# A change to a kernel

A Trainium2 kernel in raw Bass for eight cores. Each change is traced through the code before it is run; then its result is given, and at the end why.

## The inputs

From the reference program:

~~~python
D_MODEL = 1024
BATCH = 8
SEQ = 2048
DEPTH = 4
N_MEM = 256
MLP_HIDDEN = 4 * D_MODEL
RMS_EPS = 1e-6
LN_EPS = 1e-5
MASK_VALUE = -1e30
MIN_FORGET = 1e-20
N_MIXERS = 3
LAYER_KINDS = tuple(i % N_MIXERS for i in range(DEPTH))
N_PER_KIND = tuple(LAYER_KINDS.count(k) for k in range(N_MIXERS))
HGRN_HEAD_DIM = 128
HGRN_HEADS = D_MODEL // HGRN_HEAD_DIM
HGRN_WIDTH = HGRN_HEADS * HGRN_HEAD_DIM
HGRN_CHUNK = 64
SWA_HEAD_DIM = 64
SWA_Q_HEADS = D_MODEL // SWA_HEAD_DIM
SWA_KV_HEADS = 2
SWA_GROUP = SWA_Q_HEADS // SWA_KV_HEADS
SWA_WINDOW = 128
SWA_BLOCK = SWA_WINDOW
SWA_Q_WIDTH = SWA_Q_HEADS * SWA_HEAD_DIM
SWA_KV_WIDTH = SWA_KV_HEADS * SWA_HEAD_DIM
ROPE_THETA = 10000.0
CONV_DIM = D_MODEL
CONV_WIDTH = 31
XA_HEADS = 4
XA_HEAD_DIM = 128
XA_WIDTH = XA_HEADS * XA_HEAD_DIM
A_IN = 4 * HGRN_WIDTH + XA_WIDTH
B_IN = SWA_Q_WIDTH + 2 * SWA_KV_WIDTH + XA_WIDTH
C_IN = 2 * CONV_DIM + XA_WIDTH
kernel_name = "hybrid_hgrn2_swa_conformer_trunk"
def setup_inputs(seed: int = 0) -> dict:
    key = jax.random.key(seed)
    ks = iter(jax.random.split(key, 64))
    def nrm(shape, scale):
        return scale * jax.random.normal(next(ks), shape, jnp.float32)
    def gain(shape):
        return 1.0 + 0.05 * jax.random.normal(next(ks), shape, jnp.float32)
    NA, NB, NC = N_PER_KIND
    res = 0.5
    offsets = jax.random.randint(next(ks), (BATCH, 1), 0, 4096, dtype=jnp.int32)
    positions = offsets + jnp.arange(SEQ, dtype=jnp.int32)[None, :]
    return {
        "x": nrm((BATCH, SEQ, D_MODEL), 1.0),
        "mem": nrm((BATCH, N_MEM, D_MODEL), 1.0),
        "positions": positions,
        "norm_mix_g": gain((DEPTH, D_MODEL)),
        "norm_mlp_g": gain((DEPTH, D_MODEL)),
        "mem_norm_g": gain((DEPTH, D_MODEL)),
        "xa_w_kv": nrm((DEPTH, D_MODEL, 2 * XA_WIDTH), D_MODEL ** -0.5),
        "xa_q_norm_g": gain((DEPTH, XA_HEAD_DIM)),
        "xa_k_norm_g": gain((DEPTH, XA_HEAD_DIM)),
        "mlp_w_up": nrm((DEPTH, D_MODEL, MLP_HIDDEN), D_MODEL ** -0.5),
        "mlp_w_down": nrm((DEPTH, MLP_HIDDEN, D_MODEL), res * MLP_HIDDEN ** -0.5),
        "hgrn_lb_logits": nrm((DEPTH, HGRN_WIDTH), 0.5),
        "a_w_in": nrm((NA, D_MODEL, A_IN), D_MODEL ** -0.5),
        "a_o_norm_g": gain((NA, HGRN_WIDTH)),
        "a_w_out": nrm((NA, HGRN_WIDTH + XA_WIDTH, D_MODEL), res * (HGRN_WIDTH + XA_WIDTH) ** -0.5),
        "b_w_in": nrm((NB, D_MODEL, B_IN), D_MODEL ** -0.5),
        "b_q_norm_g": gain((NB, SWA_HEAD_DIM)),
        "b_k_norm_g": gain((NB, SWA_HEAD_DIM)),
        "b_sinks": nrm((NB, SWA_Q_HEADS), 0.5),
        "b_w_out": nrm((NB, SWA_Q_WIDTH + XA_WIDTH, D_MODEL), res * (SWA_Q_WIDTH + XA_WIDTH) ** -0.5),
        "c_w_in": nrm((NC, D_MODEL, C_IN), D_MODEL ** -0.5),
        "c_conv_w": nrm((NC, CONV_WIDTH, CONV_DIM), CONV_WIDTH ** -0.5),
        "c_conv_b": nrm((NC, CONV_DIM), 0.02),
        "c_ln_g": gain((NC, CONV_DIM)),
        "c_ln_b": nrm((NC, CONV_DIM), 0.02),
        "c_w_out": nrm((NC, CONV_DIM + XA_WIDTH, D_MODEL), res * (CONV_DIM + XA_WIDTH) ** -0.5),
    }
~~~

## The kernel

This version passes the check below. Parts that the changes do not touch are left out, as marked.

~~~python
import contextlib
import math
import numpy as np
import concourse.bass as bass
import concourse.mybir as mybir
from concourse.bass_utils import run_bass_kernel_spmd
F32 = mybir.dt.float32
BF16 = mybir.dt.bfloat16
I32 = mybir.dt.int32
AF = mybir.ActivationFunctionType
ALU = mybir.AluOpType
D = 1024
# ... lines 13 to 81 left out
def pack_vecs(inp):
    vp = VecPack()
    for l in range(DEPTH):
        vp.add_feat("nmix%d" % l, inp["norm_mix_g"][l])
        vp.add_feat("nmlp%d" % l, inp["norm_mlp_g"][l])
        vp.add_feat("nmem%d" % l, inp["mem_norm_g"][l])
        vp.add_feat("xaq%d" % l, inp["xa_q_norm_g"][l])
        vp.add_feat("xak%d" % l, inp["xa_k_norm_g"][l])
        vp.add_feat("lbl%d" % l, inp["hgrn_lb_logits"][l])
    for i in range(2):
        vp.add_feat("aon%d" % i, inp["a_o_norm_g"][i])
    vp.add_feat("bq", np.tile(inp["b_q_norm_g"][0], 2))
    vp.add_feat("bk", np.tile(inp["b_k_norm_g"][0], 2))
    sk = np.asarray(inp["b_sinks"][0], np.float32)[HEAD_ORDER]
    vp.add("sink", np.tile(sk[None, :], (128, 1)))
    vp.add("cbp", np.repeat(np.asarray(inp["c_conv_b"][0], np.float32).reshape(64, 16).T, 8, axis=0))
    vp.add_feat("lng", inp["c_ln_g"][0])
    vp.add_feat("lnb", inp["c_ln_b"][0])
    return vp
# ... lines 101 to 110 left out
def layer_weights(inp, l):
# ... lines 112 to 126 left out
        win = w[:, np.concatenate(cols)]
        wo = np.asarray(inp["b_w_out"][idx])
        wout = wo[np.concatenate(hc + [np.arange(1024, 1536)])]
    else:
        w = np.asarray(inp["c_w_in"][idx])
        cols = []
        for c in range(8):
            cols.append(np.arange(c * 128, (c + 1) * 128))
            cols.append(np.arange(1024 + c * 128, 1024 + (c + 1) * 128))
        cols.append(np.arange(2048, 2560))
        win = w[:, np.concatenate(cols)]
        wout = inp["c_w_out"][idx]
    return {
        "win%d" % l: np.ascontiguousarray(win, dtype=np.float32),
        "wout%d" % l: np.ascontiguousarray(wout, dtype=np.float32),
        "wup%d" % l: np.ascontiguousarray(inp["mlp_w_up"][l], dtype=np.float32),
        "wdn%d" % l: np.ascontiguousarray(inp["mlp_w_down"][l], dtype=np.float32),
        "wkv%d" % l: np.ascontiguousarray(inp["xa_w_kv"][l], dtype=np.float32),
# ... lines 145 to 151 stand in the diff
          "lnsqD": "ln_dve", "lnmm": "ln_dve", "lnvar": "ln_dve", "lnsubD": "ln_dve", "lnmul": "ln_dve",
          "lnsqP": "ln_pool", "lnsubP": "ln_pool", "gE": "glu_act", "gL": "glu_act", "gS": "glu_act",
          "sden": "sden_dve", "srec": "sden_dve"}
class Signals:
    def __init__(self, nc, stack, known, order):
        self.order = {} if order is None else order
        self.nc = nc
        self.stack = stack
        self.known = known
        self.sem = {}
        self.total = {}
        self.value = {}
    def handle(self, name):
        name = SHARED.get(name, name)
        if name not in self.sem:
            self.sem[name] = self.stack.enter_context(self.nc.semaphore("s_" + name))
            self.total[name] = 0
        return self.sem[name]
    def up(self, name, key, by=1):
        s = self.handle(name)
        assert (name, key) not in self.value, (name, key)
        shared = SHARED.get(name, name)
        self.total[shared] += by
        self.value[name, key] = self.total[shared]
        self.order.setdefault((name, key), len(self.order))
        return s, by
    def at(self, name, key):
        return self.handle(name), 1 if self.known is None else self.known[name, key]
# ... lines 180 to 183 left out
    def wait_ge(self, sem, value):
        if sem is None or self.passed.get(sem.name, 0) >= value:
            return
        self.passed[sem.name] = value
        self.e.wait_ge(sem, value)
# ... lines 189 to 207 left out
def build_pass(vidx, nv, known, ended, order):
# ... lines 209 to 234 left out
    kxa = sbuf("kxa", [128, 4, 256], BF16)
    vxa = sbuf("vxa", [128, 2, 512], BF16)
    rmem = sbuf("rmem", [128, 256], F32)
    small = sbuf("small", [128, 112], F32)
# ... lines 239 to 241 left out
    ps = stack.enter_context(nc.psum_tensor("ps", [128, 8, 512], F32))
    sig = Signals(nc, stack, known, order)
    up, at = sig.up, sig.at
# ... lines 245 to 259 left out
    def mx(block, off, shape, dtype):
        o = (block * T * 2 + off) // 4
        assert o + words(shape, dtype) <= 12 * T // 2
        return shaped(mixw[:, o:o + words(shape, dtype)], shape, dtype)
    def V(name, j=0):
        c = vidx[name] + j
        return vec[:, c:c + 1]
# ... lines 267 to 279 left out
    def hold(b, name, key):
        before = emptied.get(b)
        emptied[b] = (name, key)
        return at(*before) if before else (None, 0)
# ... lines 284 to 329 left out
        for hp in range(4):
# ... lines 331 to 335 left out
        for _ in range(n):
# ... lines 337 to 366 left out
    def nm_bufs(w, g):
        if w == 0:
            return mx(0, 0, [8, GS], BF16), mx(4, 2048 * (g % 2), [GS], F32)
# ... lines 370 to 372 left out
    def nm_sqf(c):
        return mx(0, 2048 * c, [GS], F32)
    def nm_four(q):
        return mx(7, 2048 + 1024 * q, [GS], BF16)
    def nm_sqf_act(act, l, g, cs):
        for c in cs:
# ... lines 379 to 381 left out
            act.e.activation(nm_sqf(c), xT[:, c, gs(g)], AF.Square).then_inc(*up("nsqA", (l, 0, g, c)))
# ... lines 383 to 394 left out
    def nm_sq_act(act, l, w, g, cs=range(8)):
        sq, _ = nm_bufs(w, g)
        if nm_fours(l, w, g):
            nm_sqf_act(act, l, g, cs)
# ... lines 399 to 403 left out
        for c in cs:
            if c not in nm_pool(l, w):
                act.wait_ge(*x_ready(l, w, g, c))
                act.e.activation(sq[:, c, :], xT[:, c, gs(g)], AF.Square).then_inc(*up("nsqA", (l, w, g, c)))
    def nm_sq_pool(pool, l, w, g, cs=None):
        sq, _ = nm_bufs(w, g)
# ... lines 410 to 413 left out
        for c in cs or nm_pool(l, w):
            pool.wait_ge(*x_ready(l, w, g, c))
            pool.e.tensor_tensor(sq[:, c, :], xT[:, c, gs(g)], xT[:, c, gs(g)], ALU.mult).then_inc(
                *up("nsqP", (l, w, g, c)))
    def nm_pe(pe, l, w, g, b):
        sq, _ = nm_bufs(w, g)
        pe.wait_ge(*hold(b, "nLn", (l, w, g)))
# ... lines 421 to 424 left out
        else:
            for c in range(8):
                pe.wait_ge(*at("nsqP" if c in nm_pool(l, w) else "nsqA", (l, w, g, c)))
                ins = pe.e.matmul(ps[:, b, :], onesb, sq[:, c, :], start=c == 0, stop=c == 7)
# ... lines 429 to 432 left out
        _, rs = nm_bufs(w, g)
# ... lines 434 to 438 left out
        act.wait_ge(*at("nLn", (l, w, g)))
        act.e.activation(rs, rs, AF.Exp, scale=-0.5).then_inc(*up("nrs", (l, w, g)))
    def nm_h_dve(dve, l, w, g, cs=range(8)):
        _, rs = nm_bufs(w, g)
        dve.wait_ge(*at("nrs", (l, w, g)))
        for c in cs:
            dve.e.scalar_tensor_tensor(hT[:, c, gs(g)], xT[:, c, gs(g)], V(("nmlp%d" if w else "nmix%d") % l, c), rs,
                                       ALU.mult, ALU.mult).then_inc(*up("nh", (l, w, g, c)))
    def h_ready(l, w, g):
        return at("nh", (l, w, g, 7))
    def kv_bufs(l, hp=0):
        if l == 0:
            return (mx(5, 0, [8, 256], F32), mx(7, 0, [8, 256], BF16), mx(5, 0, [2, 256], F32), mx(5, 2048, [2, 256], BF16))
        return (sc(16384, [8, 256], F32), sc(24576, [8, 256], BF16), mx(2, 2048 * hp, [2, 256], F32),
                mx(3, 1024 * hp, [2, 256], BF16))
    def kv_load_sp(sp, l):
        mf, _, _, _ = kv_bufs(l)
# ... lines 456 to 476 stand in the diff
            ins = acc(pe, ps[:, b, hh * 256:(hh + 1) * 256],
                      [(wt[:, kc, hh * 128:(hh + 1) * 128], memn[:, kc, :]) for kc in range(8)])
        ins.then_inc(*up("pe_kvk", (l, hp)))
        wl.done(wi, "pe_kvk", (l, hp))
        kv_bank[l, hp] = (b, b2)
    kv_bank = {}
    def kv_ones_pe(pe, l, hp):
# ... lines 484 to 490 stand in the diff
        act.wait_ge(*at("pe_kvk", (l, hp)))
        act.e.activation(ksq, ps[:, kv_bank[l, hp][0], :].rearrange("p (a b) -> p a b", a=2), AF.Square).then_inc(
            *up("kvsq", (l, hp)))
    def kv_rs_act(act, l, hp):
        _, _, krs, _ = kv_bufs(l, hp)
        act.wait_ge(*at("pe_kvs", (l, hp)))
        if l == 0 and hp > 0:
            act.wait_ge(*at("kxa", (l, hp - 1)))
        act.e.activation(krs, ps[:, kv_bank[l, hp][1], :].rearrange("p (a b) -> p a b", a=2), AF.Ln, bias=CC(C_EPSR),
                         scale=1.0 / 128).then_inc(*up("kvLn", (l, hp)))
        act.wait_ge(*at("kvLn", (l, hp)))
        act.e.activation(krs, krs, AF.Exp, scale=-0.5).then_inc(*up("kvrs", (l, hp)))
    def kv_keys_dve(dve, l, hp):
        _, _, krs, _ = kv_bufs(l, hp)
        b, _ = kv_bank[l, hp]
        dve.wait_ge(*at("kvrs", (l, hp)))
# ... lines 507 to 519 stand in the diff
                      [(memn[:, kc, m * 128:(m + 1) * 128], wt[:, kc, :]) for kc in range(8)])
        ins.then_inc(*up("pe_kvv", (l, vp)))
        wl.done(wi, "pe_kvv", (l, vp))
        kv_bank[l, 2 + vp] = (b, b)
    def kv_values_act(act, l, vp):
        b, _ = kv_bank[l, 2 + vp]
# ... lines 526 to 539 stand in the diff
        act.e.activation(rmem[:], ps[:, b, 0:256], AF.Ln, bias=CC(C_EPSR), scale=1.0 / D).then_inc(*up("rmemLn", 0))
        act.wait_ge(*at("rmemLn", 0))
        act.e.activation(rmem[:], rmem[:], AF.Exp, scale=-0.5).then_inc(*up("rmem", 0))
    def xa_bufs(l, j):
        o = 24064 + 5120 * (j % 2) if KINDS[l] == 2 else 5120 * (j % 3)
        return sc(o, [GS], BF16), sc(o + 1024, [GS], F32), sc(o + 3072, [2, GS], BF16)
    def xa_banks(l, j):
        return (3, 4, 5, 4, 7) if KINDS[l] == 2 else (5 * (j % 2), 1, 2, 4, 1)
    def xa_P_pe(pe, l, j):
        g, h = divmod(j, 4)
        wi = W["xw", l][h // 2]
        b = xa_banks(l, j)[0]
        pe.wait_ge(*hold(b, "xq", (l, j)))
        pe.wait_ge(*landed(wi))
        proj(pe, b, wtile(wi), (h % 2) * 128, g).then_inc(*up("pe_xP", (l, j)))
        if g == 3 and h % 2 == 1:
            wl.done(wi, "pe_xP", (l, j))
    def xa_SS_pe(pe, l, j):
        sq, _, _ = xa_bufs(l, j)
        b = xa_banks(l, j)[1]
        pe.wait_ge(*hold(b, "xLn", (l, j)))
        pe.wait_ge(*at("xsq", (l, j)))
        acc(pe, ps[:, b, :], [(onesb, sq)]).then_inc(*up("pe_xSS", (l, j)))
    def xa_SC_pe(pe, l, j):
        g, h = divmod(j, 4)
        b = xa_banks(l, j)[2]
        pe.wait_ge(*hold(b, "xE", (l, j)))
        pe.wait_ge(*hold(b + 1, "xE", (l, j)))
        pe.wait_ge(*at("xq", (l, j)))
        if j == 0:
            pe.wait_ge(*at("kxa", (l, 1)))
        for m in range(2):
            ins = acc(pe, ps[:, b + m, :], [(kxa[:, h, m * 128:(m + 1) * 128], mt(8 + h, g))])
        ins.then_inc(*up("pe_xSC", (l, j)))
    def xa_PV_pe(pe, l, j):
        g, h = divmod(j, 4)
        _, _, ee = xa_bufs(l, j)
        _, _, _, bn, bd = xa_banks(l, j)
        pe.wait_ge(*hold(bd, "xLd", (l, j)))
# ... lines 579 to 585 stand in the diff
    def xa_sq_act(act, l, j):
        sq, _, _ = xa_bufs(l, j)
        act.wait_ge(*at("pe_xP", (l, j)))
        act.e.activation(sq, ps[:, xa_banks(l, j)[0], :], AF.Square).then_inc(*up("xsq", (l, j)))
    def xa_ln_act(act, l, j):
        _, rs, _ = xa_bufs(l, j)
        act.wait_ge(*at("pe_xSS", (l, j)))
        n = 2 if KINDS[l] == 2 else 3
        if j >= n:
            act.wait_ge(*at("xo", (l, j - n)))
        act.e.activation(rs, ps[:, xa_banks(l, j)[1], :], AF.Ln, bias=CC(C_EPSR), scale=1.0 / 128).then_inc(
            *up("xLn", (l, j)))
    def xa_ex_act(act, l, j):
        _, rs, _ = xa_bufs(l, j)
        act.wait_ge(*at("xLn", (l, j)))
        act.e.activation(rs, rs, AF.Exp, scale=-0.5).then_inc(*up("xrs", (l, j)))
    def xa_E_act(act, l, j):
        _, _, ee = xa_bufs(l, j)
# ... lines 604 to 607 left out
        _, rs, _ = xa_bufs(l, j)
# ... lines 609 to 612 left out
    def xa_q_dve(dve, l, j):
        g, h = divmod(j, 4)
        _, rs, _ = xa_bufs(l, j)
        dve.wait_ge(*at("xrs", (l, j)))
        dve.e.tensor_tensor(mt(8 + h, g), ps[:, xa_banks(l, j)[0], :], rs, ALU.mult).then_inc(*up("xq", (l, j)))
    def xa_o_dve(dve, l, j):
        g, h = divmod(j, 4)
        _, rs, _ = xa_bufs(l, j)
        dve.wait_ge(*at("xrd", (l, j)))
        dve.e.tensor_tensor(mt(8 + h, g), ps[:, xa_banks(l, j)[3], :], rs, ALU.mult).then_inc(*up("xo", (l, j)))
# ... lines 623 to 635 left out
    def opm_pe(pe, l, u, b):
        o, g = opm_unit(l, u)
        wi = W["ob", l][o // 2]
        pe.wait_ge(*hold(b, "opm", (l, u)))
# ... lines 640 to 658 left out
    def opx_pe(pe, l, g, o, b):
        wi = W["ws", l][o // 4]
        pe.wait_ge(*hold(b, "opx", (l, g, o)))
# ... lines 662 to 687 left out
    def up_pe(pe, l, hp, j, g):
        wi = W["up", l, hp][j // 2]
        b = next_bank()
        pe.wait_ge(*hold(b, "relu", (l, hp, j, g)))
# ... lines 692 to 698 left out
    def up_act(act, l, hp, j, g):
# ... lines 700 to 706 left out
        act.e.activation(hid(hp, j)[:, gs(g)], r, AF.Square).then_inc(*up("hid", (l, hp, j, g)))
    def dn_pe(pe, l, hp, o, g):
        wi = W["dn", l, hp][o // 2]
        b = next_bank()
        pe.wait_ge(*hold(b, "dnadd", (l, hp, o, g)))
# ... lines 712 to 730 left out
        for hp in range(4):
# ... lines 732 to 747 left out
        for hp in range(4):
# ... lines 749 to 767 left out
    def op_and_mlp_dve(dve, l):
# ... lines 769 to 775 left out
        for hp in range(4):
            if hp == 1 and l + 1 < DEPTH:
                kv_memn_dve(dve, l + 1)
# ... lines 779 to 816 left out
    rp_pos, rp_a1, rp_a2, rp_a3 = mx(4, 0, [GS], I32), mx(4, 2048, [GS], F32), mx(5, 0, [GS], F32), mx(5, 2048, [GS], F32)
# ... lines 818 to 823 left out
    def rope_dve(dve):
# ... lines 825 to 827 left out
        for g in range(NG):
# ... lines 829 to 831 left out
            dve.e.tensor_scalar(rp_a1, rp_a1, CC(C_INVF), None, ALU.mult).then_inc(*up("rpang", (g, 0)))
            for w in range(2):
# ... lines 834 to 836 left out
                dve.e.tensor_scalar(rp_a2, rp_a1, 1.0 / TWO_PI, MAGIC, ALU.mult, ALU.add).then_inc(*up("rpstep", (g, w, 0)))
# ... lines 838 to 842 left out
                dve.e.scalar_tensor_tensor(rp_a3, rp_a2, -C1, rp_a1, ALU.mult, ALU.add).then_inc(*up("rpstep", (g, w, 2)))
# ... lines 844 to 847 left out
                dve.e.scalar_tensor_tensor(rp_a3, rp_a2, -C2, rp_a3, ALU.mult, ALU.add).then_inc(*up("rpstep", (g, w, 3)))
# ... lines 849 to 853 left out
    def sink_act(act):
        act.e.activation(small[:, 64:80], vec[:, vidx["sink"]:vidx["sink"] + 16], AF.Exp).then_inc(*up("esink", 0))
    NU = 8 * NG
    def lb_act(act):
        e_ = small[:, 24:56].rearrange("p (l c) -> p l c", l=4)
        for ll in range(4):
            act.e.activation(e_[:, ll, :], vec[:, vidx["lbl%d" % ll]:vidx["lbl%d" % ll] + 8], AF.Exp).then_inc(*up("lbexp", ll))
    def lb_dve(dve):
        e_ = small[:, 24:56].rearrange("p (l c) -> p l c", l=4)
        tot, lb, oml = small[:, 56:64], small[:, 8:16], small[:, 16:24]
# ... lines 864 to 872 left out
        dve.e.tensor_tensor(lb, lb, tot, ALU.mult).then_inc(*up("lbs", 4))
        dve.wait_ge(*at("lbs", 4))
        dve.e.tensor_scalar(oml, lb, -1.0, 1.0, ALU.mult, ALU.add).then_inc(*up("lbs", 5))
        dve.e.tensor_scalar(small[:, 96:104], lb, -1.0, 1e-20, ALU.mult, ALU.add).then_inc(*up("lbs", 6))
    def hg_FG(k):
        return mx(8, 4096 * (k % 3), [2, GS], F32)
    def hg_LF(k):
        return mx(11, 2048 * (k % 2), [GS], F32)
# ... lines 881 to 887 left out
    def hg_H(k):
        o = 14464 + 7168 * (k % 2)
        return {"qq": sc(o, [2, GS], BF16), "r1": sc(o, [GS], F32), "kk": sc(o + 2048, [4, 256], BF16),
                "am": sc(o + 2048, [4, 128], BF16), "k2t": sc(o + 4096, [4, 128], BF16), "sq": sc(o + 4096, [GS], BF16),
# ... lines 892 to 896 left out
    BF_, BG_, BQ_, BV_, BA_, BK_, BO_, BT_ = range(8)
    def hg_pe(pe, l):
        fill = iter(range(8))
        for i in range(NU + 3):
            if i < NU:
# ... lines 902 to 904 left out
                pe.wait_ge(*hold(BF_, "hE1", (l, i)))
                if h == 0:
                    proj_behind_norm(pe, BF_, wf, 0, l, 0, g)
                else:
                    proj(pe, BF_, wf, 0, g)
                if l == 0 and i < 3:
                    nm_pe(pe, 0, 0, i + 1, BO_)
            else:
                opm_pe(pe, l, next(fill), BF_)
            if i >= 3:
                hg_o_pe(pe, l, i - 3)
            if i < NU:
                pe.wait_ge(*hold(BG_, "hsgt", (l, i)))
                proj(pe, BG_, wf, 128, g).then_inc(*up("pe_hFG", (l, i)))
                if g == 3:
                    wl.done(W["fg", l][h], "pe_hFG", (l, i))
            else:
                opm_pe(pe, l, next(fill), BG_)
            if i >= 3:
                k = i - 3
                pe.wait_ge(*hold(BQ_, "hLnS", (l, k)))
                pe.wait_ge(*at("hSQ", (l, k)))
                acc(pe, ps[:, BQ_, :], [(onesb, hg_H(k)["sq"])]).then_inc(*up("pe_hSS", (l, k)))
            if 0 <= i - 2 < NU:
# ... lines 929 to 931 left out
                pe.wait_ge(*hold(BA_, "ham", (l, k)))
# ... lines 933 to 937 left out
                pe.wait_ge(*hold(BT_, "hk2t", (l, k)))
# ... lines 939 to 942 left out
            if 0 <= i - 1 < NU:
# ... lines 944 to 947 left out
                pe.wait_ge(*hold(BV_, "hvtk", (l, k)))
# ... lines 949 to 952 left out
            if 0 <= i - 2 < NU:
                k = i - 2
                H = hg_H(k)
                pe.wait_ge(*hold(BK_, "hST", (l, k, hg_end(k))))
                pe.wait_ge(*at("hk2t", (l, k)))
                pe.wait_ge(*at("hvtk", (l, k)))
                for c in range(4):
                    ins = acc(pe, ps[:, BK_, c * 128:(c + 1) * 128], [(H["k2t"][:, c, :], H["vtk"][:, c, :])])
                ins.then_inc(*up("pe_hKV", (l, k)))
            if 0 <= i - 1 < NU:
                pe.wait_ge(*hold(BQ_, "hqe", (l, i - 1)))
                proj(pe, BQ_, wq, 0, (i - 1) % 4).then_inc(*up("pe_hQ", (l, i - 1)))
                if (i - 1) % 4 == 3:
                    wl.done(W["qv", l][(i - 1) // 4], "pe_hQ", (l, i - 1))
            elif i > NU:
                opm_pe(pe, l, next(fill), BQ_)
            if l > 0 and i == 0:
                nm_pe(pe, l, 0, 3, BO_)
                kv_keys_pe(pe, l, 0, BA_, BT_)
                kv_keys_pe(pe, l, 1, BK_, BO_)
                kv_values_pe(pe, l, 0, BV_)
                kv_values_pe(pe, l, 1, BQ_)
# ... lines 975 to 987 stand in the diff
        pe.wait_ge(*at("ham", (l, k)))
        pe.wait_ge(*at("hsbf", (l, k)))
        pe.wait_ge(*at("hqs", (l, k)))
        for c in range(4):
            ins = acc(pe, ps[:, BO_, c * 128:(c + 1) * 128],
                      [(H["vtk"][:, c, :], H["am"][:, c, :]), (H["sbf"][:, c, :], H["qq"][:, 1, c * 128:(c + 1) * 128])])
        ins.then_inc(*up("pe_hO", (l, k)))
    def hg_act(act, l):
        for i in range(NU + 3):
            if i >= 3:
                k = i - 3
                act.wait_ge(*at("pe_hO", (l, k)))
                act.e.activation(hg_H(k)["sq"], ps[:, BO_, :], AF.Square).then_inc(*up("hSQ", (l, k)))
# ... lines 1001 to 1006 stand in the diff
                if i >= 3:
                    act.wait_ge(*at("hkk", (l, i - 3)))
                    act.wait_ge(*at("hsgt", (l, i - 3)))
                act.e.activation(fg, ps[:, BF_:BF_ + 2, :], AF.Exp, scale=-1.0).then_inc(*up("hE1", (l, i)))
                if l > 0 and i == 0:
                    nm_rs_act(act, l, 0, 3)
            if 0 <= i - 2 < NU:
                k = i - 2
                act.wait_ge(*at("pe_hT", (l, k)))
                act.e.activation(hg_H(k)["k2t"], ps[:, BT_, 0:256].bitcast(BF16).rearrange("p (a b) -> p a b", a=4),
                                 AF.Copy).then_inc(*up("hk2t", (l, k)))
            if i >= 3:
                k = i - 3
                r1 = hg_H(k)["r1"]
                act.wait_ge(*at("pe_hSS", (l, k)))
                act.e.activation(r1, ps[:, BQ_, :], AF.Ln, bias=CC(C_EPSR), scale=1.0 / 128).then_inc(*up("hLnS", (l, k)))
                act.wait_ge(*at("hLnS", (l, k)))
                act.e.activation(r1, r1, AF.Exp, scale=-0.5).then_inc(*up("hrs", (l, k)))
            if i < NU:
                act.wait_ge(*at("hE1", (l, i)))
                act.e.activation(fg, fg, AF.Ln, bias=1.0).then_inc(*up("hL1", (l, i)))
                if l > 0 and i == 0:
                    kv_sq_act(act, l, 0)
# ... lines 1030 to 1032 left out
                else:
                    act.e.activation(fg, fg, AF.Exp, scale=-1.0).then_inc(*up("hE2", (l, i)))
                    if i == 0:
                        kv_sq_act(act, l, 1)
            if 0 <= i - 1 < NU:
                k = i - 1
                ex = hg_EX(k)["all"]
                act.wait_ge(*at("hee", (l, k)))
                act.e.activation(ex, ex, AF.Exp).then_inc(*up("hEx", (l, k)))
            if i < NU:
                act.wait_ge(*at("hlf", (l, i)))
                if l == 0:
                    act.e.activation(fg[:, 0, :], fg[:, 0, :], AF.Exp, scale=-1.0).then_inc(*up("hE2", (l, i)))
                else:
                    h = i // 4
                    act.e.activation(hg_LF(i), hg_LF(i), AF.Ln, bias=small[:, 8 + h:9 + h]).then_inc(*up("hL3", (l, i)))
            if 0 <= i - 1 < NU:
                k = i - 1
                act.wait_ge(*at("pe_hV", (l, k)))
                act.e.activation(hg_H(k)["vtk"], ps[:, BV_, :].rearrange("p (a b) -> p a b", a=4), AF.Copy,
                                 scale=-1.0).then_inc(*up("hvtk", (l, k)))
            if l > 0 and i == 0:
                for n in range(2):
# ... lines 1056 to 1071 stand in the diff
            if 0 <= i - 2 < NU:
                k = i - 2
                h = k // 4
                H, X = hg_H(k), hg_EX(k)
                dve.wait_ge(*at("hEx", (l, k)))
                dve.wait_ge(*at("hE2", (l, k)))
                if k >= 2:
                    dve.wait_ge(*at("pe_hO", (l, k - 2)))
                dve.e.scalar_tensor_tensor(H["kk"].rearrange("p i (r t) -> p (i r) t", r=2)[:, :, 0:64],
                                           hg_FG(k)[:, 0, :].rearrange("p (c t) -> p c t", c=8), 1.0,
                                           X["k"].rearrange("p (c t) -> p c t", c=8),
                                           ALU.subtract, ALU.mult).then_inc(*up("hkk", (l, k)))
                dve.wait_ge(*at("pe_hQ", (l, k)))
                if k >= 2:
                    dve.wait_ge(*at("hmix", (l, k - 2)))
                if l == 0:
                    dve.e.tensor_tensor(H["qq"][:, 0, :], ps[:, BQ_, :], X["q"], ALU.mult).then_inc(*up("hqe", (l, k)))
                else:
                    dve.e.scalar_tensor_tensor(H["qq"][:, 0, :], ps[:, BQ_, :], small[:, 16 + h:17 + h], X["q"], ALU.mult,
                                               ALU.mult).then_inc(*up("hqe", (l, k)))
            if 0 <= i - 1 < NU:
                k = i - 1
                dve.wait_ge(*(at("hlf", (l, k)) if l == 0 else at("hL3", (l, k))))
# ... lines 1095 to 1100 stand in the diff
                        kv_keys_dve(dve, l, n)
            if 0 <= i - 2 < NU:
                k = i - 2
                dve.wait_ge(*at("pe_hT", (l, k)))
                dve.e.tensor_tensor(hg_H(k)["am"], ps[:, BA_, :].rearrange("p (a b) -> p a b", a=4),
                                    maskA[:, None, :].to_broadcast([128, 4, 128]), ALU.mult).then_inc(*up("ham", (l, k)))
            if 0 <= i - 2 < NU:
                k = i - 2
                g = k % 4
                r0 = (4 * k) % 8
                dve.wait_ge(*at("pe_hKV", (l, k)))
                if g == 0:
                    dve.wait_ge(*at("hS0", (l, k)))
                for c in range(hg_end(k) + 1):
                    if c > 0 or g > 0:
                        dve.wait_ge(*at("hST", (l, k, c - 1) if c > 0 else (l, k - 1, 3)))
                    if c == 0 and k >= 2:
                        dve.wait_ge(*at("hsbf", (l, k - 2)))
                    if c == 3 and k >= 1:
                        dve.wait_ge(*at("hsbf", (l, k - 1)))
                    dve.e.scalar_tensor_tensor(hg_S[:, (r0 + c + 1) % 8, :], hg_S[:, r0 + c, :], hg_EX(k)["c"][:, c, 1:2],
                                               ps[:, BK_, c * 128:(c + 1) * 128], ALU.mult, ALU.add).then_inc(
                                                   *up("hST", (l, k, c)))
            if i >= 3:
# ... lines 1125 to 1127 left out
                dve.e.tensor_tensor(r1, ps[:, BO_, :], r1, ALU.mult).then_inc(*up("hr1", (l, k)))
            if l == 0 and i < 3:
                nm_h_dve(dve, 0, 0, i + 1, range(4))
            if i < NU:
                h = i // 4
                fg, lf = hg_FG(i), hg_LF(i)
                if l == 0:
                    dve.wait_ge(*at("hL1", (l, i)))
                    dve.e.tensor_scalar(lf, fg[:, 0, :], -1.0, LN_MIN, ALU.mult, ALU.max).then_inc(*up("hlf", (l, i)))
                    dve.wait_ge(*at("hE2g", (l, i)))
                else:
                    dve.wait_ge(*at("hE2", (l, i)))
                    dve.e.scalar_tensor_tensor(lf, fg[:, 0, :], small[:, 16 + h:17 + h],
                                               small[:, 96 + h:97 + h].to_broadcast([128, GS]), ALU.mult, ALU.max).then_inc(
                                                   *up("hlf", (l, i)))
                if i >= 4:
                    dve.wait_ge(*at("hmix", (l, i - 4)))
                dve.e.scalar_tensor_tensor(hg_SG(i), ps[:, BG_, :], V("aon%d" % idx, h), fg[:, 1, :], ALU.mult,
# ... lines 1146 to 1155 stand in the diff
        for i in range(NU + 3):
            if i == 0:
                if l > 0:
                    pool.wait_ge(*at("hE1", (l, 0)))
                pool.e.memset(hg_rr[:, 0:1], 0.0).then_inc(*up("hrr0", l))
                pool.wait_ge(*at("hrr0", l))
            if l == 0 and i < 3:
                nm_sq_pool(pool, 0, 0, i + 1)
            if 2 <= i <= NU + 1:
                load_until(pool, "pe_hQ", (l, i - 2))
            if 0 <= i - 2 < NU:
                k = i - 2
                H, ee = hg_H(k), hg_EX(k)["c"]
                kk = H["kk"]
                pool.wait_ge(*at("hkk", (l, k)))
                pool.e.tensor_tensor(kk[:, :, 64:128], kk[:, :, 0:64], ee[:, :, 2:3].to_broadcast([128, 4, 64]),
                                     ALU.mult).then_inc(*up("hkk2", (l, k)))
                pool.wait_ge(*at("hqe", (l, k)))
                qe, qs = H["qq"][:, 0, :], H["qq"][:, 1, :]
                pool.e.tensor_tensor(qs.rearrange("p (i r t) -> p i r t", r=2, t=64), qe.rearrange("p (i r t) -> p i r t", r=2, t=64),
                                     ee[:, :, 0:2][:, :, :, None].to_broadcast([128, 4, 2, 64]), ALU.mult).then_inc(
                                         *up("hqs", (l, k)))
            if l > 0 and i == 1:
                load_until(pool, "pe_kvk", (l, 1))
# ... lines 1180 to 1206 left out
            if i >= 3:
# ... lines 1208 to 1213 left out
                if l == 0 and k == 20:
                    pool.wait_ge(*at("pe_kvv", (0, 1)))
                pool.e.tensor_tensor(mt(h, g), hg_H(k)["r1"], hg_SG(k), ALU.mult).then_inc(*up("hmix", (l, k)))
# ... lines 1217 to 1310 left out
    sw_vtk = mx(10, 0, [16, 2, 65], BF16)
# ... lines 1312 to 1315 left out
    def sw_A(v, m):
        a = (2 * v + m) % 4
        o = 4160 + 544 * a
        return sc((12288, 14336, 24576, 26624)[a], [2, GS], BF16), mx(10, o, [2, 128], BF16), mx(10, o + 512, [4], F32)
    def sw_dst(u):
        return mt(8, u) if u < 4 else mt((u - 4) // 4, (u - 4) % 4)
    def sw_scores_pe(pe, l, v, m):
        c, g = divmod(v - 4, 4)
        ee, _, _ = sw_A(v, m)
        b = 4 + 2 * m
        i0 = 4 * g + 2 * m
        pe.wait_ge(*hold(b, "sE", (l, v, m)))
        pe.wait_ge(*hold(b + 1, "sE", (l, v, m)))
# ... lines 1329 to 1344 left out
    def sw_out_pe(pe, l, v, m):
        c, g = divmod(v - 4, 4)
        ee, _, _ = sw_A(v, m)
        i0 = 4 * g + 2 * m
        pe.wait_ge(*hold(3, "so", (l, v, m)))
# ... lines 1350 to 1360 left out
    def sw_proj_pe(pe, l, i):
# ... lines 1362 to 1365 left out
        pe.wait_ge(*hold(i % 2, "sqn", (l, i)))
# ... lines 1367 to 1369 left out
        if i < 4:
            pe.wait_ge(*hold(3, "svtk", (l, g)))
# ... lines 1372 to 1380 left out
    def sw_pe(pe, l):
        fill = iter(range(8))
        sw_proj_pe(pe, l, 0)
        for i in range(NSU + 3):
# ... lines 1385 to 1387 left out
            if i < NSU:
                pe.wait_ge(*hold(2, "sLn", (l, i)))
# ... lines 1390 to 1399 left out
            if 0 <= i - 1 < NSU:
                b = sw_rb(i - 1)
                pe.wait_ge(*hold(b, "st2", (l, i - 1)))
# ... lines 1403 to 1408 left out
            if i < 2:
                kv_keys_pe(pe, l, i, 4 + i, 6)
            if i in (2, 3):
                kv_ones_pe(pe, l, i - 2)
            if i in (3, 4):
                kv_values_pe(pe, l, i - 3, 3)
            if 4 <= v - 1 < NSU:
                pe.wait_ge(*hold(2, "scp", (l, v - 1)))
# ... lines 1417 to 1426 left out
    def sw_act(act, l):
        for i in range(NSU + 3):
            v = i - 2
            if i < NSU:
                sq, _, rs, _ = sw_Q(i)
                act.wait_ge(*at("pe_sP", (l, i)))
                act.e.activation(sq, ps[:, i % 2, :], AF.Square).then_inc(*up("ssq", (l, i)))
# ... lines 1434 to 1452 left out
            if i in (1, 2):
                kv_sq_act(act, l, i - 1)
            if i in (3, 4):
                kv_rs_act(act, l, i - 3)
            if i in (4, 5):
                kv_values_act(act, l, i - 4)
    def sw_exp_act(act, l, v, m):
        ee, _, _ = sw_A(v, m)
# ... lines 1461 to 1463 left out
    def sw_o_dve(dve, l, v, m):
        c = (v - 4) // 4
        _, o_, dn = sw_A(v, m)
# ... lines 1467 to 1471 left out
        dve.e.tensor_tensor(d4, po[:, :, :, 64], small[:, 64 + 2 * c:66 + 2 * c][:, None, :].to_broadcast([128, 2, 2]),
# ... lines 1473 to 1478 left out
        dve.e.tensor_tensor(o_.rearrange("p b (h d) -> p b h d", h=2), po[:, :, :, 0:64],
                            d4[:, :, :, None].to_broadcast([128, 2, 2, 64]), ALU.mult).then_inc(*up("so", (l, v, m)))
    def sw_dve(dve, l):
        for i in range(NSU + 3):
# ... lines 1483 to 1485 left out
            if 0 <= i - 1 < NSU:
# ... lines 1487 to 1492 left out
                dve.e.scalar_tensor_tensor(qn, ps[:, u % 2, :], V("bk" if u < 4 else "bq"), rs, ALU.mult, ALU.mult).then_inc(
# ... lines 1494 to 1498 left out
            if 0 <= i - 1 < NSU:
# ... lines 1500 to 1503 left out
                dve.e.tensor_tensor(t2, ps[:, sw_rb(u), :], sinT[:, gs(g)], ALU.mult).then_inc(*up("st2", (l, u)))
# ... lines 1505 to 1512 left out
            if i in (3, 4):
                kv_keys_dve(dve, l, i - 3)
            for u in {NSU: (0, 1), NSU + 1: (2, 3), NSU + 2: (4, 5, 6, 7)}.get(i, ()):
                opm_dve(dve, l, u)
    def sw_pool(pool, l):
        pool.wait_ge(*at("pe_sP", (l, 0)))
        pool.e.memset(sw_vtk[:, :, :, 64:65], 1.0).then_inc(*up("svone", l))
        for i in range(NSU + 1):
            if 0 <= i - 1 < NSU:
# ... lines 1522 to 1525 left out
                pool.e.tensor_tensor(rs, qn, cosT[:, gs(u % 4)], ALU.mult).then_inc(*up("st1", (l, u)))
# ... lines 1527 to 1543 left out
    def cv_u2(c):
        return mx(5, 4160 * (c % 2), [8, UW], BF16)
    blk5 = blkm.rearrange("p (c q) -> p c q", c=16)[:, None, :, :].to_broadcast([128, NSH, 16, PH])
    def cv_pe(pe, l):
        for n in range(max(NCV, XAEND)):
            j, odd = divmod(n - XA0, 2)
            if n < 32:
# ... lines 1551 to 1555 left out
                pe.wait_ge(*hold(1, "gE", n))
# ... lines 1557 to 1561 left out
            if n < 32:
                pe.wait_ge(*hold(0, "gu", n))
# ... lines 1564 to 1567 left out
            if 0 <= m < 32:
                c, a = m // 4, 2 * (m % 4)
                pe.wait_ge(*hold(2, "cvev", (m, 1)))
# ... lines 1571 to 1581 left out
            if n == 0:
                nm_pe(pe, l, 0, 3, 7)
                kv_keys_pe(pe, l, 0, 3, 7)
                kv_keys_pe(pe, l, 1, 4, 5)
                kv_values_pe(pe, l, 0, 5)
                kv_values_pe(pe, l, 1, 6)
            if n == 1:
                for i in range(2):
                    kv_ones_pe(pe, l, i)
    def cv_act(act, l):
        for n in range(max(NCV, XAEND)):
# ... lines 1593 to 1609 left out
            if 0 <= m < 32:
# ... lines 1611 to 1616 left out
                for k in range(2):
                    act.e.activation(y2[:, (a + k) % 4, :], ps[:, 2, k * TP:(k + 1) * TP], AF.Identity,
                                     bias=V("cbp", c * 8 + a + k)).then_inc(*up("cvev", (m, k)))
# ... lines 1620 to 1623 left out
            if n == 0:
                nm_rs_act(act, l, 0, 3)
                for i in range(2):
                    kv_sq_act(act, l, i)
                for i in range(2):
                    kv_values_act(act, l, i)
            if n == 1:
                for i in range(2):
                    kv_rs_act(act, l, i)
    def cv_dve(dve, l):
        for n in range(max(NCV, XAEND)):
            j, odd = divmod(n - XA0, 2)
            m = n - LAG + 1
            if 0 <= m < 32:
# ... lines 1638 to 1641 left out
                for k in range(2):
                    kv = cv_kt(c)[:, (a + k) * KROW:(a + k + 1) * KROW].rearrange("p (d q) -> p d q", d=NSH)[:, :, None, :]
                    dve.e.tensor_tensor(cv_wm(m, k), kv.to_broadcast([128, NSH, 16, PH]), blk5, ALU.mult).then_inc(
                        *up("cvwm", (m, k)))
            if n < 32:
# ... lines 1647 to 1651 left out
                dve.e.tensor_tensor(cv_u(c)[:, :, 64 * g:64 * g + 64], ps[:, 0, :].rearrange("k (s p) -> k p s", p=PH),
                                    cv_t(n).rearrange("k (s p) -> k p s", p=PH), ALU.mult).then_inc(*up("gu", n))
# ... lines 1654 to 1659 left out
            if n == 2:
                for i in range(2):
                    kv_keys_dve(dve, l, i)
# ... lines 1663 to 1715 left out
    def ln_bufs(g):
        o = 10240 * (g % 2)
        return {"sq": [sc(o + 1024 * i, [GS], BF16) for i in (0, 1, 4, 5, 6, 7, 8, 9)], "mu": sc(o + 2048, [GS], F32),
# ... lines 1719 to 1721 left out
    def ln_pe(pe, l, g):
# ... lines 1723 to 1725 left out
        pe.wait_ge(*hold(b1, "lnmu", g))
# ... lines 1727 to 1730 left out
        pe.wait_ge(*hold(b2, "lnvar", g))
        for c in range(8):
            pe.wait_ge(*at("lnsq" + LN_ENG[c], (g, c)))
            ins = pe.e.matmul(ps[:, b2, :], onesb, L["sq"][c], start=c == 0, stop=c == 7)
        ins.then_inc(*up("pe_lnq", g))
    def ln_act(act, l, g):
        L = ln_bufs(g)
        b1, b2 = ln_bank[g]
        for c in range(8):
            if LN_ENG[c] == "A":
# ... lines 1741 to 1743 left out
                act.e.activation(L["sq"][c], mt(c, g), AF.Square).then_inc(*up("lnsqA", (g, c)))
# ... lines 1745 to 1750 left out
        for c in range(8):
            act.wait_ge(*at("lnmul", (g, c)))
            act.e.activation(mt(c, g), L["t"][c % 3], AF.Silu, bias=V("lnb", c), scale=V("lng", c)).then_inc(
                *up("cvsilu", (l, g, c)))
    def ln_dve(dve, l, g):
        L = ln_bufs(g)
        b1, b2 = ln_bank[g]
        for c in range(8):
            if LN_ENG[c] == "D":
# ... lines 1760 to 1762 left out
                dve.e.tensor_tensor(L["sq"][c], mt(c, g), mt(c, g), ALU.mult).then_inc(*up("lnsqD", (g, c)))
        dve.wait_ge(*at("lnmu", g))
        dve.wait_ge(*at("pe_lnq", g))
        dve.e.tensor_tensor(L["t"][0], L["mu"], L["mu"], ALU.mult).then_inc(*up("lnmm", g))
        dve.wait_ge(*at("lnmm", g))
        dve.e.scalar_tensor_tensor(L["t"][0], ps[:, b2, :], 1.0 / D, L["t"][0], ALU.mult, ALU.subtract).then_inc(*up("lnvar", g))
        dve.wait_ge(*at("lnrs", g))
        for c in range(8):
# ... lines 1771 to 1778 left out
            dve.e.tensor_tensor(t, t, L["rs"], ALU.mult).then_inc(*up("lnmul", (g, c)))
    def ln_pool(pool, l, g):
        L = ln_bufs(g)
        for c in range(8):
            if LN_ENG[c] == "P":
# ... lines 1784 to 1786 left out
                pool.e.tensor_tensor(L["sq"][c], mt(c, g), mt(c, g), ALU.mult).then_inc(*up("lnsqP", (g, c)))
# ... lines 1788 to 1808 left out
    with stack, nc.Block() as block:
        @block.tensor
        def _(e):
            pe = Lane(e)
            pe.wait_ge(*at("cstb", 0))
            nm_pe(pe, 0, 0, 0, BO_)
# ... lines 1815 to 1903 left out
    _, first, wl = build_pass(vidx, nv, None, None, None)
    _, second, _ = build_pass(vidx, nv, None, wl.ends, first.order)
    nc, _, _ = build_pass(vidx, nv, second.value, wl.ends, first.order)
    return nc
_CACHE = {}
def kernel(**inputs):
    inp = inputs
    vp = pack_vecs(inp)
    vecs = vp.build()
    if "nc" not in _CACHE:
        _CACHE["nc"] = build_program(vp.idx, vecs.shape[1])
# ... lines 1915 to 1932 left out
~~~

## The check

Each version is built for the chip and then run in the instruction-level simulator with its race detector on. The run must end, and the outputs must be finite and agree with the reference within bounds. A version can fail by a data race, a semaphore race, a deadlock, NaN or inf, wrong values, a read of memory that it has not written, or a refusal by the build. The simulator fills memory that was never written with NaN and refuses most reads of bytes that still belong to an earlier tile.

## Change 1, to the kernel above

~~~diff
--- before.py
+++ after.py
@@ -145,7 +145,7 @@
     }
 WIN_COLS = {0: 4608, 1: 1792, 2: 2560}
 SHARED = {"lbexp": "start_act", "esink": "start_act",
-          "memsq": "kv_act", "rmemLn": "kv_act", "rmem": "kv_act", "kvsq": "kv_act", "kvLn": "kv_act", "kvrs": "kv_act",
+          "memsq": "kv_dve", "kvraw": "kv_dve", "kvsqD": "kv_dve", "vxaD": "kv_dve", "rmemLn": "kv_act", "rmem": "kv_act", "kvsq": "kv_act", "kvLn": "kv_act", "kvrs": "kv_act",
           "hrr0": "fill_pool", "hS0": "fill_pool", "svone": "fill_pool", "u2pad": "fill_pool",
           "rpang": "rope_dve", "rpstep": "rope_dve", "rppos": "rope_dve", "rpred": "rope_dve",
           "lnsqA": "ln_act", "lnmu": "ln_act", "lnLn": "ln_act", "lnrs": "ln_act",
@@ -456,21 +456,22 @@
         if l > 0:
             sp.wait_ge(*h_ready(l - 1, 1, 3))
         sp.e.dma_start(out=mf, in_=mem_d.rearrange("k p t -> p k t")).then_inc(*up("memx", l, 16))
-    def kv_memn_dve(dve, l):
+    def kv_memn_dve(dve, l, cs=range(8)):
         mf, memn, _, _ = kv_bufs(l)
         dve.wait_ge(*at("memx", l))
         if l == 0:
             dve.wait_ge(*at("rmem", 0))
-        dve.e.tensor_scalar(small[:, 2:3], V("xak%d" % l), V("xaq%d" % l), 128.0 ** -0.5, ALU.mult, ALU.mult).then_inc(
-            *up("kgain", l))
-        for c in range(8):
+        if 0 in cs:
+            dve.e.tensor_scalar(small[:, 2:3], V("xak%d" % l), V("xaq%d" % l), 128.0 ** -0.5, ALU.mult, ALU.mult).then_inc(
+                *up("kgain", l))
+        for c in cs:
             dve.e.scalar_tensor_tensor(memn[:, c, :], mf[:, c, :], V("nmem%d" % l, c), rmem[:], ALU.mult, ALU.mult).then_inc(
                 *up("memn", (l, c)))
     def kv_keys_pe(pe, l, hp, b, b2):
         _, memn, _, ksq = kv_bufs(l, hp)
         wi = W["kv", l][hp]
         wt = wtile(wi)
-        pe.wait_ge(*hold(b, "kxa", (l, hp)))
+        pe.wait_ge(*hold(b, "kxa" if l > 0 else "kvraw", (l, hp)))
         pe.wait_ge(*at("memn", (l, 7)))
         pe.wait_ge(*landed(wi))
         for hh in range(2):
@@ -484,7 +485,7 @@
         _, _, _, ksq = kv_bufs(l, hp)
         b2 = kv_bank[l, hp][1]
         pe.wait_ge(*hold(b2, "kvLn", (l, hp)))
-        pe.wait_ge(*at("kvsq", (l, hp)))
+        pe.wait_ge(*at("kvsq" if l > 0 else "kvsqD", (l, hp)))
         acc(pe, ps[:, b2, :], [(onesb, ksq)]).then_inc(*up("pe_kvs", (l, hp)))
     def kv_sq_act(act, l, hp):
         _, _, _, ksq = kv_bufs(l, hp)
@@ -507,13 +508,16 @@
         dve.wait_ge(*at("kgain", l))
         if l > 0:
             dve.wait_ge(*at("pe_xPV", (l - 1, 15)))
-        dve.e.scalar_tensor_tensor(kxa[:, 2 * hp:2 * hp + 2, :], ps[:, b, :].rearrange("p (a b) -> p a b", a=2),
+        if l == 0:
+            dve.wait_ge(*at("kvraw", (l, hp)))
+        raw = kv_raw if l == 0 else ps[:, b, :].rearrange("p (a b) -> p a b", a=2)
+        dve.e.scalar_tensor_tensor(kxa[:, 2 * hp:2 * hp + 2, :], raw,
                                    small[:, 2:3], krs, ALU.mult, ALU.mult).then_inc(*up("kxa", (l, hp)))
     def kv_values_pe(pe, l, vp, b):
         _, memn, _, _ = kv_bufs(l)
         wi = W["kv", l][2 + vp]
         wt = wtile(wi)
-        pe.wait_ge(*hold(b, "vxa", (l, vp)))
+        pe.wait_ge(*hold(b, "vxa" if l > 0 else "vxaD", (l, vp)))
         pe.wait_ge(*landed(wi))
         for m in range(2):
             ins = acc(pe, ps[:, b, m * 256:(m + 1) * 256],
@@ -526,14 +530,34 @@
         act.wait_ge(*at("pe_kvv", (l, vp)))
         act.e.activation(vxa[:, :, vp * 256:(vp + 1) * 256], ps[:, b, :].rearrange("p (a b) -> p a b", a=2),
                          AF.Copy).then_inc(*up("vxa", (l, vp)))
-    def rmem_act_sq(act):
+    def memsq_dve(dve, p):
         mf, sq, _, _ = kv_bufs(0)
-        act.wait_ge(*at("memx", 0))
-        act.e.activation(sq, mf, AF.Square).then_inc(*up("memsq", 0))
+        dve.wait_ge(*at("memx", 0))
+        m = mf[:, 2 * p:2 * p + 2, :]
+        dve.e.tensor_tensor(sq[:, 2 * p:2 * p + 2, :], m, m, ALU.mult).then_inc(*up("memsq", p))
+    kv_raw = mx(6, 0, [2, 256], F32)
+    def kv_raw_dve(dve, hp):
+        b = kv_bank[0, hp][0]
+        dve.wait_ge(*at("pe_kvk", (0, hp)))
+        dve.wait_ge(*at("memn", (0, 7)))
+        if hp > 0:
+            dve.wait_ge(*at("kxa", (0, hp - 1)))
+        dve.e.tensor_copy(kv_raw, ps[:, b, :].rearrange("p (a b) -> p a b", a=2)).then_inc(*up("kvraw", (0, hp)))
+    def kv_sq_dve(dve, hp):
+        _, _, _, ksq = kv_bufs(0)
+        dve.wait_ge(*at("kvraw", (0, hp)))
+        if hp > 0:
+            dve.wait_ge(*at("pe_kvs", (0, hp - 1)))
+        dve.e.tensor_tensor(ksq, kv_raw, kv_raw, ALU.mult).then_inc(*up("kvsqD", (0, hp)))
+    def kv_values_dve(dve, vp):
+        b, _ = kv_bank[0, 2 + vp]
+        dve.wait_ge(*at("pe_kvv", (0, vp)))
+        dve.e.tensor_copy(vxa[:, :, vp * 256:(vp + 1) * 256], ps[:, b, :].rearrange("p (a b) -> p a b", a=2)).then_inc(
+            *up("vxaD", (0, vp)))
     def rmem_pe(pe, b):
         _, sq, _, _ = kv_bufs(0)
         pe.wait_ge(*hold(b, "rmemLn", 0))
-        pe.wait_ge(*at("memsq", 0))
+        pe.wait_ge(*at("memsq", 3))
         acc(pe, ps[:, b, 0:256], [(onesb, sq[:, c, :]) for c in range(8)]).then_inc(*up("pe_rmem", 0))
     def rmem_act(act, b):
         act.wait_ge(*at("pe_rmem", 0))
@@ -579,7 +603,7 @@
         pe.wait_ge(*hold(bn, "xo", (l, j)))
         pe.wait_ge(*at("xE", (l, j)))
         if j == 0:
-            pe.wait_ge(*at("vxa", (l, 1)))
+            pe.wait_ge(*at("vxa" if l > 0 else "vxaD", (l, 1)))
         acc(pe, ps[:, bd, :], [(onesb, ee[:, m, :]) for m in range(2)])
         acc(pe, ps[:, bn, :], [(vxa[:, m, h * 128:(h + 1) * 128], ee[:, m, :]) for m in range(2)]).then_inc(
             *up("pe_xPV", (l, j)))
@@ -975,13 +999,13 @@
                 kv_ones_pe(pe, l, 0)
                 kv_ones_pe(pe, l, 1)
             if l == 0 and i == 5:
-                rmem_pe(pe, BG_)
-            if l == 0 and 8 <= i < 12:
-                if i < 10:
-                    kv_keys_pe(pe, 0, i - 8, BG_, BF_)
-                    kv_ones_pe(pe, 0, i - 8)
-                else:
-                    kv_values_pe(pe, 0, i - 10, BG_)
+                rmem_pe(pe, BO_)
+            if l == 0 and i in (8, 10):
+                kv_keys_pe(pe, 0, i // 2 - 4, BO_, BO_)
+            if l == 0 and i in (9, 11):
+                kv_ones_pe(pe, 0, i // 2 - 4)
+            if l == 0 and i in (12, 13):
+                kv_values_pe(pe, 0, i - 12, BO_)
     def hg_o_pe(pe, l, k):
         H = hg_H(k)
         pe.wait_ge(*hold(BO_, "hr1", (l, k)))
@@ -1001,6 +1025,10 @@
             if l == 0 and i < 3:
                 nm_sq_act(act, 0, 0, i + 1)
                 nm_rs_act(act, 0, 0, i + 1)
+            if l == 0 and i == 6:
+                rmem_act(act, BO_)
+            if l == 0 and i in (10, 12):
+                kv_rs_act(act, 0, i // 2 - 5)
             if i < NU:
                 fg = hg_FG(i)
                 act.wait_ge(*at("pe_hFG", (l, i)))
@@ -1056,16 +1084,6 @@
                     kv_values_act(act, l, n)
                 for n in range(2):
                     kv_rs_act(act, l, n)
-            if l == 0 and i == 4:
-                rmem_act_sq(act)
-            if l == 0 and i == 5:
-                rmem_act(act, BG_)
-            if l == 0 and 8 <= i < 12:
-                if i < 10:
-                    kv_sq_act(act, 0, i - 8)
-                    kv_rs_act(act, 0, i - 8)
-                else:
-                    kv_values_act(act, 0, i - 10)
     def hg_dve(dve, l):
         idx = KINDS[:l].count(0)
         for i in range(NU + 3):
@@ -1095,6 +1113,10 @@
                 if k >= 1:
                     dve.wait_ge(*at("hee", (l, k - 1)))
                 dve.e.tensor_tensor_scan(hg_BB, chm, hg_LF(k), 0.0, ALU.mult, ALU.add).then_inc(*up("hscan", (l, k)))
+                if l == 0 and i in (9, 11):
+                    kv_raw_dve(dve, i // 2 - 4)
+                if l == 0 and i in (13, 14):
+                    kv_values_dve(dve, i - 13)
                 if l > 0 and i == 1:
                     nm_h_dve(dve, l, 0, 3)
                     for n in range(2):
@@ -1146,10 +1168,15 @@
                                            ALU.mult).then_inc(*up("hsgt", (l, i)))
             if l == 0 and i < 3:
                 nm_h_dve(dve, 0, 0, i + 1, range(4, 8))
-            if l == 0 and i == 7:
-                kv_memn_dve(dve, 0)
-            if l == 0 and 8 <= i < 10:
-                kv_keys_dve(dve, 0, i - 8)
+            if l == 0 and i in (3, 4):
+                for p in range(2):
+                    memsq_dve(dve, 2 * (i - 3) + p)
+            if l == 0 and i in (6, 7):
+                kv_memn_dve(dve, 0, range(4 * (i - 6), 4 * (i - 6) + 4))
+            if l == 0 and i in (9, 11):
+                kv_sq_dve(dve, i // 2 - 4)
+            if l == 0 and i in (10, 12):
+                kv_keys_dve(dve, 0, i // 2 - 5)
             for u in {NU: (0, 1), NU + 1: (2, 3, 4), NU + 2: (5, 6, 7)}.get(i, ()):
                 opm_dve(dve, l, u)
     def hg_pool(pool, l):
~~~

### Trace

**Step 1. The hunks.**
- SHARED: `memsq`, `kvraw`, `kvsqD` and `vxaD` share the semaphore `kv_dve`; `kv_act` loses `memsq`.
- `kv_memn_dve`: gains `cs`; `kgain` only if 0 is in `cs`.
- `kv_keys_pe`, `kv_ones_pe`, `kv_values_pe`: for l = 0 they use `kvraw`, `kvsqD` and `vxaD`.
- `kv_keys_dve`: for l = 0 reads `kv_raw` in place of PSUM.
- New `memsq_dve`, `kv_raw` (block 6 of `mixw`), `kv_raw_dve`, `kv_sq_dve`, `kv_values_dve`; `rmem_pe` waits `memsq` 3.
- `xa_PV_pe`: waits `vxaD` for l = 0.
- `hg_pe`: the layer-0 memory work moves from BG_/BF_ to BO_, at i = 5, 8 to 13.
- `hg_act`: `rmem_act` at i = 6, `kv_rs_act` at i = 10 and 12, all near the top; the old block at the bottom of the loop is removed.
- `hg_dve`: raw copies and value copies after the scan; squares, memn and keys at the bottom.

**Step 2. Shared semaphore.** Do all increments of `kv_dve` come from one engine, in traced order? `memsq` p = 0, 1 at i = 3 and p = 2, 3 at i = 4 give 1 to 4. Then `kvraw` (0,0) = 5 and `kvsqD` (0,0) = 6 at i = 9, `kvraw` (0,1) = 7 and `kvsqD` (0,1) = 8 at i = 11, and `vxaD` = 9 and 10 at i = 13 and 14. Every one is called from `hg_dve`, and VectorE is a strict FIFO, so `wait memsq 3` is value 4 and covers the three before it. `kv_act` holds only ScalarE signals, starting with `rmemLn` = 1 and `rmem` = 2. No mixed producers.

**Step 3. `kgain` and memn halves.** i = 6 passes range(0, 4), so `kgain` rises once; i = 7 passes range(4, 8) without it. `up` asserts unique keys and none repeats. `memn` overwrites `sq` (both `mx(7, 0, ...)`): it waits `rmem`, which follows `pe_rmem`, the last reader of `sq`. Ordered.

**Step 4. Does `kv_raw` overlay live bytes?** `mf` is `mx(5, 0, [8, 256], F32)`, 8192 bytes per partition. A block is T*2 = 4096 bytes, so it covers blocks 5 and 6. `kv_raw` is 2048 bytes at block 6, over chunks 4 and 5 of `mf`. `kv_raw_dve` waits `memn` (0,7), after every read of `mf`. For hp = 1 it waits `kxa` (0,0), the last reader of the first raw copy. `krs` at `mx(5, 0)` and `ksq` at `mx(5, 2048)` do not overlap it. `kv_sq_dve` for hp = 1 waits `pe_kvs` (0,0) before rewriting `ksq`. The overlay is closed by `dve.wait_ge(*at("memn", (0, 7)))`.

**Step 5. Operand legality.** `memsq_dve` squares two SBUF operands starting on partition 0. `tensor_copy` reads fp32 PSUM and writes SBUF; the Trainium skill's PSUM page permits VectorE one PSUM input. `kv_keys_dve` now has no PSUM input. Nothing here is barred.

**Step 6. BO_ on TensorE at i = 5 and 6.** `hold(b, name, key)` returns a wait on the previous `emptied[b]` and then records the new emptying signal. At i = 5, `hg_o_pe(pe, 0, 2)` records `hr1` (0,2). At the bottom of i = 5, `rmem_pe(pe, BO_)` runs `hold(b, "rmemLn", 0)`: it waits `hr1` (0,2) and records `rmemLn`. VectorE issues `hr1` (0,2) in its own i = 5, which does not depend on `rmem`, so this wait can clear.

At i = 6, `if i >= 3: hg_o_pe(pe, l, i - 3)` runs with k = 3. Its first wait is `pe.wait_ge(*hold(BO_, "hr1", (l, k)))`, now a wait on `rmemLn` 0, the value 1 of `kv_act`. No printed call between uses BO_: `nm_pe` on BO_ is limited to `i < 3` for layer 0, and the projections at i = 6 use BF_.

**Step 7. Who raises `rmemLn`, and when?** `rmem_act` raises it, called in `hg_act` at `if l == 0 and i == 6: rmem_act(act, BO_)`. The code above it in the same iteration is:

`if i >= 3: k = i - 3; act.wait_ge(*at("pe_hO", (l, k)))`, followed by the Square that raises `hSQ`.

With i = 6 this is k = 3, so ScalarE waits for `pe_hO` (0,3). That signal is raised by the last matmul of `hg_o_pe(pe, 0, 3)`, the call that stands behind the `rmemLn` wait.

Could ScalarE's wait already be met? `pe_hO` (0,3) is raised only there, and `Lane.wait_ge` skips only values already waited for; no earlier ScalarE iteration waits for k = 3. Could TensorE's `rmemLn` wait be skipped? That needs an earlier TensorE wait on `kv_act` for at least 1; every such value is produced at or after `rmem_act`, so a wait of that kind would itself block.

The cycle is complete: TensorE i = 6 waits `rmemLn`; ScalarE i = 6 waits `pe_hO` (0,3) before issuing `rmem_act`; `pe_hO` (0,3) needs TensorE to pass. Each queue is in order, so neither can reach the other's instruction. The removed code called `rmem_act` at the bottom of ScalarE's i = 5, ahead of that wait, and on BG_.

**Step 8. The other moved ScalarE calls.** `kv_ones_pe(0)` at TensorE i = 9 takes BO_ and records `kvLn` (0,0). TensorE i = 10 runs `hg_o_pe` with k = 7, which waits `kvLn` (0,0). ScalarE i = 10 waits `pe_hO` (0,7) first and then calls `kv_rs_act`. This is the same cycle, repeated at i = 11/12 for hp = 1. It would be met only later.

**Step 9. The VectorE drains of BO_.** `kv_keys_pe` at i = 8 records `kvraw` (0,0), and TensorE i = 9 waits for it in `hg_o_pe(6)`. `kv_raw_dve` at VectorE i = 9 stands after the scan and before the `hr1` code of that iteration, so it does not wait on `pe_hO` (0,6). `vxaD` at i = 13 and 14 sits in the same spot. `kv_ones_pe` at i = 9 waits `kvsqD` (0,0), issued at the bottom of VectorE i = 9; nothing later on TensorE is needed for that. The VectorE placement is sound; only ScalarE's is late.

**Step 10. Could something fail before i = 6?** New earlier accesses are `memsq_dve` at i = 3 and 4 and `rmem_pe` at i = 5. `memsq_dve` writes block 7, where `nm_four` also lies at bytes 2048 onward. VectorE reaches i = 3 only after `nm_h_dve` for the group of i = 2, whose `nrs` wait follows `nLn` and thus the norm matmuls of layer 0 up to that group. Input `mf` is covered by `memx`. No earlier fault appears.

**Step 11. Weighing.** The certain fault is the circular wait at i = 6 of layer 0 between TensorE and ScalarE, independent of timing. The repeats at i = 10 and 12 lie behind it, and no race or legality fault was found ahead of it. The forecast is a deadlock.

Verdict before the run: it deadlocks (chance of passing: 3 in 100).

### Result

The version deadlocked.

~~~text
DeadlockException: Deadlock detected!
simulate(): machine quiescent with 5 timeline(s) still parked — deadlock:
  Core 0: PE waits for ACT, ACT waits for PE.
  Core 0: PE is stuck at I-603 (EventSemaphore, just after kernel.py:350): s_kv_act (Sem132) is 0 and must be >= 1. ACT I-22728 (Activation, kernel.py:564) would add 1, but comes 3 instructions after I-22725, where ACT is stuck; 23 more instructions would add to it.
  Core 0: ACT is stuck at I-22725 (EventSemaphore, just before kernel.py:1024): s_pe_hO (Sem122) is 3 and must be >= 4. PE I-614 (Matmult, kernel.py:350) would add 1, but comes 11 instructions after I-603, where PE is stuck; 60 more instructions would add to it.
  Core 0: PL is stuck at I-33932 (EventSemaphore, just before kernel.py:1233): s_hST (Sem125) is 15 and must be >= 19. DVE I-28924 (TensorScalarPtr, kernel.py:1143) would add 1, but comes 5 instructions after I-28919, where DVE is stuck; 224 more instructions would add to it.
  Core 0: SP is stuck at I-35743 (EventSemaphore, just before kernel.py:458): s_nh (Sem105) is 32 and must be >= 64. DVE I-29861 (TensorScalarPtr, kernel.py:445) would add 1, but comes 942 instructions after I-28919, where DVE is stuck; 223 more instructions would add to it.
  Core 0: DVE is stuck at I-28919 (EventSemaphore, just before kernel.py:1127): s_pe_hT (Sem115) is 4 and must be >= 5. PE I-639 (Matmult, kernel.py:965) would add 1, but comes 36 instructions after I-603, where PE is stuck; 59 more instructions would add to it.
~~~

## Trying a fix

Step 7 found this cycle: PE needs `s_kv_act` at 1 (0 now), ACT needs `s_pe_hO` at 4 (3 now), which is `pe_hO` (0,3). `rmem_act` must precede ACT's `pe_hO` wait; step 8's `kv_rs_act` calls at 10 and 12 need the same move.

~~~diff
--- before.py
+++ after.py
@@ -1019,4 +1019,8 @@
     def hg_act(act, l):
         for i in range(NU + 3):
+            if l == 0 and i == 6:
+                rmem_act(act, BO_)
+            if l == 0 and i in (10, 12):
+                kv_rs_act(act, 0, i // 2 - 5)
             if i >= 3:
                 k = i - 3
@@ -1026,8 +1030,4 @@
                 nm_sq_act(act, 0, 0, i + 1)
                 nm_rs_act(act, 0, 0, i + 1)
-            if l == 0 and i == 6:
-                rmem_act(act, BO_)
-            if l == 0 and i in (10, 12):
-                kv_rs_act(act, 0, i // 2 - 5)
             if i < NU:
                 fg = hg_FG(i)
~~~

`pe_rmem` and `pe_kvs` are issued at the bottom of TensorE's i = 5, 9 and 11, so ScalarE can serve them at the top of 6, 10 and 12 and release BO_ before `hg_o_pe` needs it. `kvsqD` needs only ScalarE work of the same or an earlier iteration than TensorE's. The remaining risk is the left-out weight ring, since the value products now run at i = 12 and 13. That risk looks moderate, and a pass is more likely than not. Chance of passing: 84 in 100.

The patched version passed the check.

The run confirms that the three moved ScalarE calls end the deadlock, though the patched version was not run on a chip and no run moved `rmem_act` or `kv_rs_act` alone. The patch cures the fault and keeps all of the change; `hSQ` of i = 6, 10 and 12 now queues behind the moved calls. For `rmem_act`, the bottom of ScalarE's i = 5 would also come early enough. The forecast's weight-ring risk, about left-out lines, did not materialise.

## Why change 1 failed

The rule comes from the code: `hold(b, name, key)` makes the next user of a bank wait for the signal that the previous user registered, and each engine's instructions stand in traced order. Before the change, the borrowed banks were BG_ and BF_, and the ScalarE calls that emptied them stood at the bottom of its iteration; `kxa`, which emptied BG_ after each key product, came from VectorE. `rmem_act` stood at the bottom of i = 5, ahead of the `pe_hO` wait of i = 6.

A chip would hang too: the Trainium skill's page on hangs lists unsatisfiable semaphore waits as a cause.

The trace in hindsight. Steps 6 and 7 decided it, and both hold. Step 5 overreaches with "`kv_keys_dve` now has no PSUM input": that is true for l = 0, while the code keeps `else ps[:, b, :]` for other layers. Step 8's second cycle, `kvLn` against `pe_hO` (0,7), and its repeat for hp = 1 follow from the code, but the failing run stopped before them. The patched version does not have them, because it moves `kv_rs_act` as well. Step 10's argument on `nm_four` leans on left-out lines; the patched version showed no race there in the simulator. The pass also agrees with step 9's VectorE placement and step 4's overlay, in the simulator only.

To carry over. When a PSUM bank is borrowed between two uses in a software-pipelined loop, check that the instruction emptying the borrowed bank stands on its engine's queue before any wait that needs the bank's next user, or work queued behind that user, to have run.
